# A change to a kernel

A Trainium2 kernel in raw Bass. Each change is traced through the code before it is run; then its result is given, and at the end why.

## The inputs

From the reference program:

~~~python
D_MODEL = 1024
BATCH = 1
SEQ = 256
DEPTH = 2
HEAD_DIM = 64
MOBA_HEADS = 8
MOBA_BLOCK = 256
MOBA_TOPK = 3
SB_HEADS = 8
MLA_HEADS = 8
MLA_Q_LORA = 256
MLA_KV_LORA = 128
MLA_NOPE = 64
MLA_ROPE = 32
MLA_V = 64
MLA_QK = MLA_NOPE + MLA_ROPE
ROPE_THETA = 500000.0
PARTIAL_ROT = HEAD_DIM // 4
Q_BLOCK = 128
D_FF = 2816
N_BRANCH = 3
BRANCH_W = 512
N_SUB = 3
EPS = 1e-6
MOBA_W = MOBA_HEADS * HEAD_DIM
SB_W = SB_HEADS * HEAD_DIM
SPLIT_1 = 3 * MOBA_W
SPLIT_2 = SPLIT_1 + 3 * SB_W
SPLIT_3 = SPLIT_2 + MLA_Q_LORA
SPLIT_4 = SPLIT_3 + MLA_KV_LORA
SPLIT_5 = SPLIT_4 + MLA_ROPE
N_IN = SPLIT_5 + N_BRANCH * D_MODEL
ROPE_THETA_2 = 10000.0
NORM_EPS = 1e-6
BIG = 1e9
NSA_HEADS = 8
NSA_KV_GROUPS = 2
NSA_HEADS_PER_GROUP = NSA_HEADS // NSA_KV_GROUPS
CMP_BLOCK = 32
CMP_STRIDE = 16
CMP_HIDDEN = 256
SLC_BLOCK = 64
SLC_TOPK = 16
WINDOW = 512
NSA_WIDTH = NSA_HEADS * HEAD_DIM
NSA_KV_WIDTH = NSA_KV_GROUPS * HEAD_DIM
DIFF_HEADS = 4
DIFF_QK_WIDTH = DIFF_HEADS * 2 * HEAD_DIM
def setup_inputs(seed=0):
    out = dict(first_inputs(seed))
    for name, value in second_inputs(seed + 1).items():
        if name != "x":
            out[name + "_2"] = value
    return out
def setup_inputs(seed=0):
    import zlib
    import numpy as np
    out = dict(_drawn_inputs(seed))
    spreads = {}
    factors = {'mla_q_norm': 4.281,
     'cmp_pos_k_2': 25.289,
     'cmp_k_w2_2': 2.675,
     'cmp_pos_v_2': 5.178,
     'diff_lq1_2': 4.712,
     'diff_lk1_2': 8.0,
     'diff_lq2_2': 3.483,
     'diff_lk2_2': 8.0,
     'diff_subln_2': 4.208,
     'sgu_norm_2': 8.0,
     'b_merge_2': 8.0,
     'sgu_b_2': 3.443,
     'ffn_norm_2': 2.92}
    for name, (base, spread) in spreads.items():
        noise = np.random.default_rng([zlib.crc32(name.encode()), seed]).standard_normal(out[name].shape)
        drawn = base * np.exp(spread * noise) if base else spread * noise
        out[name] = __import__('jax').numpy.asarray(drawn.astype(out[name].dtype))
    for name, factor in factors.items():
        out[name] = (out[name] * factor).astype(out[name].dtype)
    return out
~~~

## The kernel

This version passes the check below. Parts that the changes do not touch are left out, as marked.

~~~python
import math
from collections import Counter
from contextlib import ExitStack, contextmanager
import numpy as np
import concourse.bass as bass
from concourse import mybir
F32 = mybir.dt.float32
F32R = mybir.dt.float32r
I32 = mybir.dt.int32
ALU = mybir.AluOpType
ACT = mybir.ActivationFunctionType
AX = mybir.AxisListType
P = 128
S = 256
D = 1024
KD = D // P
DEPTH = 2
# ... lines 18 to 21 left out
TW = 2048
RING = 3
# ... lines 24 to 35 left out
ADA_PER_SUB = 24
ADA_UNITS = DEPTH * 3 * ADA_PER_SUB
# ... lines 38 to 66 left out
LAYER1 = {
# ... lines 68 to 95 left out
    "tile_used": 75, "ug_ready": 1, "vq_ready": 1, "vr_ready": 1, "vs_ready": 1, "vsum_ready": 1, "wt_ready":
# ... lines 97 to 107 left out
class Tally:
    def __init__(self, eng, sems):
        self.eng, self.sems, self.n, self.loops = eng, sems, Counter(), []
# ... lines 111 to 116 left out
    def counts(self, name):
        self.n[name] += 1
        return self.sems[name], UNIT.get(name, 1)
    def next(self, name, k=1):
        self.n[name] += k
        return self.sems[name], self.value(name, self.n[name])
    def nth(self, name, n):
        assert n >= 1, (name, n)
        return self.sems[name], self.value(name, n)
    @contextmanager
    def loop(self, count, per):
        before = Counter(self.n)
        with self.eng.Fori(0, count) as turn:
            self.loops.append((turn, per))
            yield turn
            self.loops.pop()
        for name in set(self.n) | set(per):
            made = self.n[name] - before[name]
            assert made in (0, per.get(name, 0)), (name, made)
            if made or not self.loops:
                self.n[name] = before[name] + per.get(name, 0) * count
def build(nc, w, ada, xin, cin, posin, const_in, block1_in, par1_in, block2_in, norms2_in, final_in, out):
    ctx = ExitStack()
    with ctx:
        def sb(name, shape, dt=F32):
            return ctx.enter_context(nc.sbuf_tensor(name, [P] + list(shape), dt))
        raw = sb("raw", [RING, TW])
        whi = sb("whi", [RING, TW], F32R)
# ... lines 145 to 152 left out
        ff = sb("ff", [4, S])
        adat = sb("adat", [2, D])
        cact = sb("cact", [D])
        merged = sb("merged", [KD, S])
        set_a = sb("set_a", [20, S])
        set_b = sb("set_b", [12, S])
        bufA = sb("bufA", [2, 384])
        bufB = sb("bufB", [2, 384])
# ... lines 161 to 163 left out
        tables2 = sb("tables2", [2, S])
        const = sb("const", [N_CONST])
        blk = sb("blk", [max(N_BLOCK1, N_BLOCK2)])
        par1_all = sb("par1_all", [DEPTH * N_PAR1])
        par1 = sb("par1", [N_PAR1])
        norms2_all = sb("norms2_all", [DEPTH * 16])
# ... lines 170 to 175 left out
        modc = sb("modc", [3, 24])
# ... lines 177 to 189 left out
        ps = ctx.enter_context(nc.psum_tensor("ps", [P, 8, 512], F32))
        def c(name, rows=P):
            a, b = CONSTS[name]
            return const[0:rows, a:b]
# ... lines 194 to 205 left out
        g_row = set_b[:, 4:8, :].rearrange("p c s -> p (c s)")
        h32 = merged
        H_BANK = (6, 7, 0, 1)
        final_row = adat[:, 0, :]
        ident = c("ident")
        stat = ps[:, 6, :].rearrange("p (c s) -> p c s", c=2)
        names = ["raw_full0", "raw_full1", "raw_full2", "hi_ready", "lo_ready", "tile_used",
                 "ada_full0", "ada_full1", "ada_used", "c_ready", "block1_over", "gt_ready", "first_used",
# ... lines 214 to 222 left out
                 "ct_ready", "ct_out", "rstd_ready", "vsum_ready", "ug_ready", "vr_ready", "oh_ready", "ol_ready",
                 "vs_ready", "sg_ready", "gh_pre", "gh_ready", "gl_ready", "lam_pre", "lam_exp",
                 "ang_ready", "tab_ready", "mix_done", "part_ready",
                 "xb32_ready", "hx_ready", "vq_ready", "odt_ready", "wt_ready"]
# ... lines 227 to 233 stand in the diff
        s_blk1 = ctx.enter_context(nc.semaphore("s_blk1"))
        s_blk2 = ctx.enter_context(nc.semaphore("s_blk2"))
        s_fnorm = ctx.enter_context(nc.semaphore("s_fnorm"))
        s_final = ctx.enter_context(nc.semaphore("s_final"))
        s_out = ctx.enter_context(nc.semaphore("s_out"))
        block = ctx.enter_context(nc.Block())
# ... lines 240 to 244 left out
        vb = set_b[:, 8:12, :].rearrange("p (t c) s -> p t (c s)", t=2)
        vm = set_a[:, 16:20, :].rearrange("p (t c) s -> p t (c s)", t=2)
        def q_sb(h, lo, hi):
            return set_b[64 * (h % 2):64 * (h % 2) + 64, h // 2, lo:hi]
        def k_sb(h, lo, hi):
            return set_b[64 * (h % 2):64 * (h % 2) + 64, 4 + h // 2, lo:hi]
# ... lines 251 to 254 left out
        pos_in = bufC[:, 0, 0:S].bitcast(I32)
        cq_raw = set_a[:, 12:15, :]
        kr = merged[64:96, 7, :]
        gs = ff[:, :, :]
        a32 = ff[:, 2:4, :]
        gate_sum = set_b[:, 0:2, :]
        up_sum = set_b[:, 2:4, :]
# ... lines 262 to 270 left out
        pcT = merged[0:N_CMP, :, :].rearrange("p a (b t) -> p (a b) t", b=2)
# ... lines 272 to 274 left out
        u_act = set_a[:, 0:4, :]
        vg = set_a[:, 4:8, :].rearrange("p (t c) s -> p t (c s)", t=2)
        hid = bufC[0:32, 0, 0:256]
# ... lines 278 to 288 stand in the diff
                self.turns, self.values, self.pair_units = turns, values, pair_units
                self.rows, self.double_turn, self.fused = rows, double_turn, fused
        def head_values(v, h, kb):
# ... lines 292 to 298 left out
                       lambda u: (64 * (u // 2 % 2), 64 * (u // 2 % 2) + 64), True)
        diff = Instance(q_sb, k_sb, 8, HD ** -0.5, 4, lambda u, kb: vb[:, kb, 128 * u:128 * u + 128], 1,
                        lambda u: (0, 128), False, fused=True)
# ... lines 302 to 314 stand in the diff
                    sp.wait_ge(sems["lo_ready"], turn * RING + j + 1)
                    sp.dma_start(raw[:, j, :], w[bass.ds(turn * RING + (RING + j), 1), :, :]
                                 .rearrange("a p n -> p (a n)")).then_inc(sems[f"raw_full{j}"], 16)
            for i in range(4):
                t, at = i // 2, slice(i % 2 * 512, i % 2 * 512 + 512)
                sp.wait_ge(s_final, i + 1)
                sp.dma_start(out[:, t, at], res[:, t, at]).then_inc(s_out, 16)
            sp.wait_ge(s_out, 64)
        @block.tensor
        def _(pe):
            T = Tally(pe, sems)
# ... lines 326 to 328 left out
            def blocks(out_ap, pairs, start=True, stop=True, skip=False):
                last = None
                for i, (sh, sl, mh, ml) in enumerate(pairs):
# ... lines 332 to 336 left out
            def tile():
                slot = T.n["lo_ready"] % RING
# ... lines 339 to 349 left out
            def features(bank, slot, width=256, nk=KD, chunks=2):
                if fresh_h[0]:
                    for k in range(KD):
                        pe.wait_ge(*T.next("h_ready"))
                        for i in range(chunks):
                            col = k * width + i * P
                            last = blocks(ps[:, bank, i * S:(i + 1) * S],
                                          [(whi[:, slot, col:col + P], wlo[:, slot, col:col + P],
# ... lines 358 to 361 left out
                for i in range(chunks):
                    last = blocks(ps[:, bank, i * S:(i + 1) * S],
                                  [(whi[:, slot, k * width + i * P:k * width + (i + 1) * P],
# ... lines 365 to 367 left out
            def tokens(bank, slot):
                for t in range(2):
                    last = blocks(ps[:, bank, t * S:(t + 1) * S],
                                  [(hhi[:, k, t * P:(t + 1) * P], hlo[:, k, t * P:(t + 1) * P],
                                    whi[:, slot, k * S:(k + 1) * S], wlo[:, slot, k * S:(k + 1) * S])
# ... lines 373 to 378 left out
                last.then_inc(*T.counts("tile_used"))
# ... lines 380 to 511 left out
                last.then_inc(*T.counts("tile_used"))
# ... lines 513 to 515 left out
            def output_projection(gate=None):
                def rows(slot, lower, c, t):
                    return blocks(ps[:, 2 * t + c, :],
                                  [(hhi[:, 4 * lower + k, t * P:(t + 1) * P], hlo[:, 4 * lower + k, t * P:(t + 1) * P],
                                    whi[:, slot, k * 512:(k + 1) * 512], wlo[:, slot, k * 512:(k + 1) * 512])
# ... lines 521 to 525 left out
                    rows(slot, 0, c_, 1).then_inc(*T.counts("tile_used"))
# ... lines 527 to 534 left out
                    rows(slot, 1, c_, 1).then_inc(*T.counts("tile_used"))
                turn_rows()
            def features_wide(bank, slot):
                order = [(i, k) for k in range(KD) for i in range(2)] if fresh_h[0] else \
                    [(i, k) for i in range(2) for k in range(KD)]
                for i, k in order:
# ... lines 541 to 543 left out
                    mm(ps[:, bank + i, :].rearrange("p (a s) -> p a s", a=2), whi[:, slot, col:col + P],
# ... lines 545 to 556 left out
                    features_wide(bank, slot).then_inc(*T.counts("tile_used"))
            def down(parity, first=False, end=False, gate=None):
# ... lines 559 to 562 left out
                for c_ in range(2):
                    for t in range(2):
                        last = blocks(ps[:, 2 * t + c_, :],
                                      [(yhi[:, parity, cc, t * P:(t + 1) * P], ylo[:, parity, cc, t * P:(t + 1) * P],
                                        whi[:, slot, cc * D + c_ * 512:cc * D + (c_ + 1) * 512],
                                        wlo[:, slot, cc * D + c_ * 512:cc * D + (c_ + 1) * 512]) for cc in range(2)],
# ... lines 569 to 571 left out
                last.then_inc(*T.counts("tile_used"))
            def ffn(gate=None):
# ... lines 574 to 576 left out
                with T.loop((NJ - 3) // 2, FFN_BODY):
                    for parity in (1, 0):
                        gate_up()
                        down(parity)
                gate_up()
                down(1)
# ... lines 583 to 595 stand in the diff
                        pe.wait_ge(*T.nth("pj_out", T.n["fills"] - 1))
                        rotate(c1("perm_moba"), set_a[:, 2 * i - 2:2 * i, :], ps[:, 6, :])
                project("tokens")
                pe.wait_ge(*T.nth("pj_out", T.n["fills"] - 1))
# ... lines 600 to 603 left out
                def beside_moba(s):
                    if s < 4:
                        project("features")
                    elif s < 6:
                        project("tokens")
                    elif s == 6:
                        project("features")
                    elif s == 7:
                        slot = tile()
                        features(open_fill(), slot, width=128, chunks=1).then_inc(*T.counts("tile_used"))
# ... lines 614 to 617 left out
                def beside_sticks(s):
                    if s == 0:
                        slot = tile()
                        bank = open_fill()
                        blocks(ps[0:96, bank, 0:S], [(whi[:, slot, k * 96:(k + 1) * 96],
                                                      wlo[:, slot, k * 96:(k + 1) * 96],
                                                      hhi[:, k, :], hlo[:, k, :]) for k in range(KD)])\
                            .then_inc(*T.counts("tile_used"))
# ... lines 626 to 632 left out
                    elif s in (1, 3, 6, 7):
# ... lines 634 to 636 left out
                    elif s == 2:
                        slot = tile()
                        wait_h(3)
                        for i in range(4):
                            bank = open_fill()
                            for j in range(2):
                                col = (2 * i + j) * MLA_QK
                                last = blocks(ps[0:96, bank, j * S:(j + 1) * S],
                                              [(whi[:, slot, k * 768 + col:k * 768 + col + MLA_QK],
# ... lines 646 to 648 left out
                            last.then_inc(*T.counts("tile_used" if i == 3 else "part_ready"))
                        pe.wait_ge(*T.nth("pj_out", T.n["fills"] - 4))
                        rotate(c1("perm_mla")[64:96, 64:128], kr, ps[64:128, 6, 0:S])
                    elif s == 4:
                        slot = tile()
                        for i in range(4):
                            bank = open_fill()
                            for j in range(2):
                                col = (2 * i + j) * P
                                last = blocks(ps[:, bank, j * S:(j + 1) * S],
                                              [(whi[:, slot, col:col + P], wlo[:, slot, col:col + P],
# ... lines 660 to 670 left out
                            last.then_inc(*T.counts("tile_used" if t == 1 else "part_ready"))
# ... lines 672 to 697 left out
            with T.loop(DEPTH, LAYER2) as layer:
                pe.wait_ge(s_blk2, layer * 16 + 16)
# ... lines 700 to 711 left out
                    tokens(open_fill(), slot).then_inc(*T.counts("tile_used"))
# ... lines 713 to 715 left out
                features(open_fill(), slot, width=128, chunks=1).then_inc(*T.counts("tile_used"))
# ... lines 717 to 734 left out
                        last.then_inc(*T.counts("tile_used"))
# ... lines 736 to 838 left out
        def _(act):
            T = Tally(act, sems)
            A = nc.scalar.activation
            def split_high():
                k = T.n["hi_ready"]
                slot = k % RING
                act.wait_ge(*T.next(f"raw_full{slot}"))
                if k - (RING - 1) >= 1:
                    act.wait_ge(*T.nth("tile_used", k - (RING - 1)))
                A(whi[:, slot, :], raw[:, slot, :], ACT.Copy).then_inc(*T.counts("hi_ready"))
            def split_ahead():
                if T.n["hi_ready"] < T.n["tile_used"] + RING:
# ... lines 851 to 854 left out
                    act.wait_ge(*T.next("tile_used"))
                else:
                    T.n["tile_used"] += 1
# ... lines 858 to 860 left out
            def take(dst, scale=1.0, rows=P):
                A(dst, taken(rows).rearrange("p (a s) -> p a s", a=2) if len(dst.shape) == 3 else taken(rows),
                  ACT.Copy, scale=scale).then_inc(*T.counts("pj_out"))
# ... lines 864 to 901 left out
            def unit_rows(order):
                for t, c_ in order:
                    x_square(t, c_)
                    if (t, c_) == (0, 1):
                        row_root(x_sums, 0, 2, r_x, T.counts("x_rms"))
                row_root(x_sums, 1, 3, r_x, T.counts("x_rms"), "xsq_ready")
                act.drain()
                A(unit_x[:, 1, side(0)], x[:, 1, side(0)], ACT.Copy, scale=r_x[:, 1:2]).then_inc(*T.counts("u1_ready"))
# ... lines 910 to 937 left out
            def pair_taken(dst, n_units):
                T.n["o_ready"] += n_units
                act.wait_ge(*T.nth("o_ready", T.n["o_ready"]))
                A(dst, ps[:, 3, 0:S], ACT.Copy).then_inc(*T.counts("yhi_ready"))
# ... lines 942 to 949 left out
            def turned(ins, u, o0):
# ... lines 951 to 954 left out
                A(bufC[:, u % 2, :], ps[:, bank, 0:384], ACT.Copy).then_inc(*T.counts("pt_ready"))
# ... lines 956 to 970 left out
            def sticks(n, beside):
                r0, o0 = T.n["r_ready"], T.n["o_ready"]
                for s in range(HEADS + 3):
                    split_ahead()
                    if 2 <= s <= HEADS + 1:
# ... lines 976 to 979 left out
                        A(bufC[:, u % 2, :], bufA[:, u % 2, :], ACT.Exp).then_inc(*T.counts("w_ready"))
# ... lines 981 to 1014 left out
            def merged_part(half):
                act.wait_ge(*T.nth("m_free", T.n["gates"] // 2 - 1 + half))
                A(hhi[:, 4 * half:4 * half + 4, :], merged[:, 4 * half:4 * half + 4, :], ACT.Copy, scale=0.5)\
# ... lines 1018 to 1030 left out
            def last_tile_done(more):
                if more is None:
                    split_ahead()
                else:
                    with act.If(more):
                        split_ahead()
            def ffn(plain, more=None):
                def gate_up():
# ... lines 1039 to 1041 left out
                    A(gate_sum, ps[:, 4:6, S:2 * S], ACT.Copy).then_inc(*T.counts("gb_ready"))
# ... lines 1043 to 1045 left out
                    act.wait_ge(*T.next("tile_used"))
                    A(up_sum, ps[:, 6:8, S:2 * S], ACT.Copy).then_inc(*T.counts("ub_ready"))
# ... lines 1048 to 1050 left out
                with T.loop((NJ - 3) // 2, FFN_BODY):
                    for _ in range(2):
                        gate_up()
                        tile_done(False)
                gate_up()
                use_ln_exp()
                last_tile_done(more)
# ... lines 1058 to 1078 stand in the diff
                    tile_done()
                    take(set_a[:, 2 * i:2 * i + 2, :])
                for i in range(2):
                    tile_done()
                    take(va[:, :, i * S:(i + 1) * S])
                def beside_moba(s):
# ... lines 1085 to 1087 left out
                    if s < 4:
                        take(set_b[:, 2 * s:2 * s + 2, :], scale=HD ** -0.5 if s < 2 else 1.0)
                    elif s < 6:
                        take(vb[:, :, (s - 4) * S:(s - 3) * S])
                    elif s == 6:
                        take(cq_raw[:, 0:2, :])
                    else:
                        A(cq_raw[:, 2, :], taken()[:, 0:S], ACT.Copy).then_inc(*T.counts("pj_out"))
                attend(moba, 0, beside_moba)
                def beside_sticks(s):
                    if s == 0:
# ... lines 1099 to 1102 left out
                        A(kr, ps[64:96, 4 + T.n["pj_out"] % 2, 0:S], ACT.Copy).then_inc(*T.counts("pj_out"))
                        for i in range(3):
                            act.wait_ge(*T.next("t2_ready"))
                            A(smallhi[:, i * S:(i + 1) * S], set_a[:, 4 + i, :], ACT.Copy)\
                                .then_inc(*T.counts("hh_ready"))
                    elif s in (1, 3, 5, 6, 7, 8):
                        merge_step({1: 0, 3: 1, 5: 2, 6: 0, 7: 1, 8: 2}[s], 0, s // 6, True)
                    elif s == 2:
# ... lines 1111 to 1116 left out
                    elif s == 4:
# ... lines 1118 to 1136 left out
            with T.loop(DEPTH, LAYER2) as layer:
                sublayer_begin(norms2[:, 0:8])
                act.wait_ge(s_blk2, layer * 16 + 16)
# ... lines 1140 to 1164 left out
                def aux(dst, src):
                    act.wait_ge(*T.next("aux_ready"))
                    A(dst, src, ACT.Copy).then_inc(*T.counts("aux_out"))
# ... lines 1168 to 1171 left out
                for kind in range(2):
                    act.wait_ge(*T.next("xb32_ready"))
                    A(smallhi[:, 0:480], xb32, ACT.Copy).then_inc(*T.counts("hx_ready"))
# ... lines 1175 to 1188 left out
                A(merged[0:N_CMP, :, :].rearrange("p a b -> p (a b)"), ps[0:N_CMP, 0:4, :].rearrange("p a b -> p (a b)"),
                  ACT.Copy).then_inc(*T.counts("ct_out"))
# ... lines 1191 to 1231 left out
                for half in range(2):
                    for k in range(3):
                        merge_step(k, 1, half)
                    if half == 0:
                        act.wait_ge(*T.next("gh_pre"))
                        A(yhi[:, 0, :, :], set_b[:, 0:4, :], ACT.Copy).then_inc(*T.counts("gh_ready"))
# ... lines 1238 to 1241 left out
                ffn(True, layer < DEPTH - 1)
        @block.vector
        def _(v):
            T = Tally(v, sems)
            tt, ts, stt = nc.vector.tensor_tensor, nc.vector.tensor_scalar, nc.vector.scalar_tensor_tensor
# ... lines 1247 to 1253 left out
            def split_low():
                slot = T.n["lo_ready"] % RING
                v.wait_ge(*T.next("hi_ready"))
                tt(wlo[:, slot, :], raw[:, slot, :], whi[:, slot, :].bitcast(F32), ALU.subtract)\
                    .then_inc(*T.counts("lo_ready"))
            def tile_done(wait=True):
                if T.n["lo_ready"] < T.n["tile_used"] + RING:
                    split_low()
                if wait:
                    v.wait_ge(*T.next("tile_used"))
                else:
                    T.n["tile_used"] += 1
            def ada_unit(out_ap):
                slot = T.n["ada_used"] % 2
                v.wait_ge(*T.next(f"ada_full{slot}"))
                nc.vector.tensor_tensor_reduce(adat[:, slot, :], adat[:, slot, :], cact[:, :], 1.0, 0.0,
                                               ALU.mult, ALU.add, out_ap).then_inc(*T.counts("ada_used"))
            def shift_scale(s):
                v.drain()
                tt(modf[:, s, 0:16], modc[:, s, 0:16], p1("ada_b", 24 * s, 16), ALU.add)
                v.drain()
                stt(out=modf[:, s, 8:16], in0=modf[:, s, 8:16], scalar=1.0, in1=p1("norm_pre", 8 * s, 8),
                    op0=ALU.add, op1=ALU.mult)
                v.drain()
            def gate_of(s, weight):
                v.drain()
                tt(modf[:, s, 16:24], modc[:, s, 16:24], p1("ada_b", 24 * s + 16, 8), ALU.add)
                v.drain()
                stt(out=modf[:, s, 16:24], in0=modf[:, s, 16:24], scalar=1.0, in1=p1("norm_post", 8 * s, 8),
                    op0=ALU.add, op1=ALU.mult)
                if weight != 1.0:
                    v.drain()
                    ts(modf[:, s, 16:24], modf[:, s, 16:24], weight, None, ALU.mult)
# ... lines 1287 to 1294 left out
            def add_result(t, ready):
                v.drain()
                v.wait_ge(*T.next(ready))
                for c_ in range(2):
                    last = stt(out=x[:, t, side(c_)], in0=res[:, t, side(c_)], scalar=r_res[:, t:t + 1],
                               in1=x[:, t, side(c_)], op0=ALU.mult, op1=ALU.add)
                    if (t, c_) != (1, 1):
                        last.then_inc(*T.counts("x_ready"))
            def add_plain(t, c_, done):
                v.wait_ge(*T.next(done))
# ... lines 1305 to 1315 stand in the diff
                    ts(unit_x[:, t, side(c_)], x[:, t, side(c_)], r_x[:, t:t + 1], None, ALU.mult)\
                        .then_inc(*T.counts("u_ready"))
            def take_gate():
                v.wait_ge(*T.next("grow_out"))
                nc.vector.tensor_copy(g_row, ps[:, 4:6, :].rearrange("p b s -> p (b s)"))
            def sublayer_end(plain, dones):
                if plain:
                    for i, (t, c_) in enumerate(((0, 0), (1, 0), (0, 1), (1, 1))):
                        add_plain(t, c_, dones[i])
                else:
                    for name in dones:
                        T.n[name] += 1
                    v.drain()
                    gated(0, 0)
                    gated(1, 0)
                    gated(0, 1)
# ... lines 1332 to 1337 stand in the diff
                    v.wait_ge(*T.next("t2_ready"))
                    nc.vector.tensor_copy(hhi[:, m, :], h32[:, m, :])
                    v.drain()
                    tt(hlo[:, m, :], h32[:, m, :], hhi[:, m, :].bitcast(F32), ALU.subtract)\
                        .then_inc(*T.counts("h_ready"))
                split_low()
# ... lines 1344 to 1347 left out
            def rope(dst, src, rot, cos, sin, scratch):
# ... lines 1349 to 1352 left out
                tt(dst, dst, scratch, ALU.add).then_inc(*T.counts("rope_done"))
                v.drain()
            rot6 = ps[:, 6, :].rearrange("p (c s) -> p c s", c=2)
            def masks(ins, u, e0):
# ... lines 1357 to 1361 left out
                for i, (a, b, m) in enumerate(((0, 128, c("negmask")[:, 128:256]), (128, 384, c("negmask")))):
                    last = nc.vector.tensor_tensor_reduce(bufA[:, u % 2, a:b], ps[:, bank, a:b], m, -ins.scale, 3e38,
                                                          ALU.add, ALU.min, nmax[:, u % 2, i:i + 1])
                last.then_inc(*T.counts("sm_ready"))
            def norms(ins, u, factor):
# ... lines 1367 to 1373 left out
                elif ins.fused and u % 2:
                    ts(r, r, lam[:, 4:5], None, ALU.mult)
                    v.drain()
                for i, (a, b) in enumerate(((0, 128), (128, 384))):
                    if ins.fused and u % 2:
                        last = stt(out=bufB[:, 0, a:b], in0=bufB[:, 1, a:b], scalar=r[:, i:i + 1],
                                   in1=bufB[:, 0, a:b], op0=ALU.mult, op1=ALU.add)
                    else:
                        last = ts(bufB[:, u % 2, a:b], bufB[:, u % 2, a:b], r[:, i:i + 1], None, ALU.mult)
                if not ins.fused or u % 2:
                    last.then_inc(*T.counts("p_ready"))
            def pair_low(n, pair):
                v.wait_ge(*T.next("yhi_ready"))
                tt(ylo[:, n % 2, pair, :], ps[:, 3, 0:S],
                   yhi[:, n % 2, pair, :].bitcast(F32), ALU.subtract).then_inc(*T.counts("y_ready"))
# ... lines 1389 to 1404 left out
            def sticks(n, beside):
                w0 = T.n["w_ready"]
                for s in range(HEADS + 3):
# ... lines 1408 to 1419 left out
                    if 1 <= s <= HEADS:
                        u = s - 1
                        v.wait_ge(*T.next("l_ready"))
                        stt(out=bufB[:, u % 2, :], in0=bufA[:, u % 2, :], scalar=0.0, in1=bufB[:, u % 2, :],
                            op0=ALU.max, op1=ALU.add).then_inc(*T.counts("sp_ready"))
# ... lines 1425 to 1429 left out
            def merge_step(k, n, half, later=False):
# ... lines 1431 to 1443 left out
                else:
                    stt(out=gs[:, :, :], in0=gs[:, :, :], scalar=1.0, in1=branch, op0=ALU.add, op1=ALU.mult)
                    v.drain()
                    tt(m, m, gs[:, :, :], ALU.add).then_inc(*T.counts("m_free"))
# ... lines 1448 to 1474 left out
            def last_tile_done(more):
                if more is None:
                    split_low()
                else:
                    apart()
                    with v.If(more):
                        split_low()
            def ffn(ada_units=0, ada_if=None, after=lambda: None, more=None, plain=False):
                chunk = [0]
                modulations = modc[:, :, :].rearrange("p a b -> p (a b)")
# ... lines 1485 to 1487 left out
                def ada(step, turn=None, count=ada_units):
# ... lines 1489 to 1501 left out
                    else:
                        apart()
                        with v.If(ada_if):
                            units()
                def gate_up():
# ... lines 1507 to 1509 left out
                    tt(gate_sum, gate_sum, ps[:, 4:6, 0:S], ALU.add).then_inc(*T.counts("ga_ready"))
# ... lines 1511 to 1513 left out
                    tt(up_sum, up_sum, ps[:, 6:8, 0:S], ALU.add).then_inc(*T.counts("ua_ready"))
# ... lines 1515 to 1522 left out
                    tt(ylo[:, parity, 0:2, :], a32, yhi[:, parity, 0:2, :].bitcast(F32), ALU.subtract)\
# ... lines 1524 to 1526 left out
                ada(0)
                gate_up()
                tile_done(False)
                ada(1)
                extra = {3: ADA_BESIDE_1, 2: ADA_BESIDE_2, 0: {}}[ada_units]
                with T.loop((NJ - 3) // 2, {**FFN_BODY, **extra}) as turn:
                    for i in range(2):
                        gate_up()
                        tile_done(False)
                        ada(2 + i, turn)
                after()
                gate_up()
                last_tile_done(more)
                T.n["tile_used"] += 1
                ada(10, count=2)
                if not plain:
# ... lines 1543 to 1586 stand in the diff
            with T.loop(DEPTH, LAYER1) as layer:
                nc.vector.tensor_copy(par1[:, :], par1_all[:, bass.ds(layer * N_PAR1, N_PAR1)])
                shift_scale(0)
                new_gain()
                ts(gate_b[:, 0:24], p1("b_gate"), 0.5, None, ALU.mult)
# ... lines 1592 to 1597 stand in the diff
                        rope(set_a[:, 2 * i - 2:2 * i, :], set_a[:, 2 * i - 2:2 * i, :], rot6, over(cos1, 2),
                             over(sin1, 2), rstd[:, :, :])
                tile_done(False)
                rope(set_a[:, 6:8, :], set_a[:, 6:8, :], rot6, over(cos1, 2), over(sin1, 2), rstd[:, :, :])
# ... lines 1602 to 1612 left out
                def beside_sticks(s):
                    if s == 0:
# ... lines 1615 to 1618 left out
                        for i in range(3):
                            g = p1("q_norm", i, 1) if i < 2 else p1("kv_norm")
                            stt(out=set_a[:, 4 + i, :], in0=cq_raw[:, i, :], scalar=g, in1=rstd[:, i // 2, :],
                                op0=ALU.mult, op1=ALU.mult).then_inc(*T.counts("t2_ready"))
                        v.drain()
                        for i in range(3):
                            v.wait_ge(*T.next("hh_ready"))
                            tt(smalllo[:, i * S:(i + 1) * S], set_a[:, 4 + i, :],
                               smallhi[:, i * S:(i + 1) * S].bitcast(F32), ALU.subtract)\
                                .then_inc(*T.counts("h_ready"))
                    elif s in (1, 3, 5, 6, 7, 8):
# ... lines 1630 to 1632 left out
                    elif s == 2:
# ... lines 1634 to 1638 left out
                    elif s == 4:
# ... lines 1640 to 1654 left out
                ffn(ada_units=2, ada_if=layer < DEPTH - 1, after=lambda: (gate_of(2, 0.5), new_gate()))
            v.nop().then_inc(*T.counts("block1_over"))
            v.wait_ge(*T.next("tab_ready"))
            cos2, sin2 = tables2[:, 0, :], tables2[:, 1, :]
            with T.loop(DEPTH, LAYER2) as layer:
                nc.vector.tensor_copy(norms2[:, :], norms2_all[:, bass.ds(layer * 16, 16)])
                nc.vector.tensor_copy(lam[:, 6:8], c("lam_init")[:, bass.ds(layer * 2, 2)])
# ... lines 1662 to 1664 left out
                v.wait_ge(s_blk2, layer * 16 + 16)
# ... lines 1666 to 1717 left out
                tt(l15, l15, over(cml[:, 0, :], N_CMP, 2), ALU.subtract).then_inc(*T.counts("cs_ready"))
# ... lines 1719 to 1734 left out
                def beside_nsa(s):
                    if s in (3, 5, 7, 9):
                        q_ = set_b[:, s - 3:s - 1, :]
# ... lines 1738 to 1743 left out
                def beside_diff(s):
# ... lines 1745 to 1747 left out
                    elif s < 10:
# ... lines 1749 to 1751 left out
                tt(rsum[:, 0, :], esum[:, :, 0], esum[:, :, 1], ALU.add).then_inc(*T.counts("vsum_ready"))
                T.n["sq_ready"] += 2
                split_low()
# ... lines 1755 to 1760 left out
                for t in range(2):
                    last = ts(vg[:, t, :], vg[:, t, :], rsum[:, 0, t:t + 1], None, ALU.mult)
                last.then_inc(*T.counts("vs_ready"))
                for i in range(4):
                    v.wait_ge(*T.next("oh_ready"))
                    last = stt(out=ylo[:, 1, i, :], in0=odt[:, i, :], scalar=lam[:, 5:6],
                               in1=yhi[:, 1, i, :].bitcast(F32), op0=ALU.mult, op1=ALU.subtract)
# ... lines 1768 to 1770 left out
                for g in range(4):
                    stt(out=set_b[:, g, :].rearrange("p (n t) -> p n t", n=2),
                        in0=sg[:, g, :].rearrange("p (n t) -> p n t", n=2), scalar=c2("sgu_norm")[:, g:g + 1],
                        in1=over(c2("sgu_b")[:, g * P:(g + 1) * P], 2), op0=ALU.mult, op1=ALU.add)
                v.drain()
                v.wait_ge(*T.next("ug_ready"))
                tt(set_b[:, 0:4, :], set_b[:, 0:4, :], u_act, ALU.mult).then_inc(*T.counts("gh_pre"))
                v.drain()
                for half in range(2):
                    for k in range(3):
                        merge_step(k, 1, half)
                    if half == 0:
                        v.wait_ge(*T.next("gh_ready"))
                        tt(ylo[:, 0, :, :], set_b[:, 0:4, :], yhi[:, 0, :, :].bitcast(F32), ALU.subtract)\
# ... lines 1785 to 1789 left out
                ffn(more=layer < DEPTH - 1, plain=True)
            v.drain()
            v.wait_ge(s_fnorm, 16)
            v.wait_ge(*T.nth("u1_ready", T.n["u_ready"] // 3))
            for t in range(2):
                for c_ in range(2):
# ... lines 1796 to 1809 stand in the diff
                    g.dma_start(adat[:, i, :], ada[bass.ds(turn * 2 + (18 + i), 1), :, :]
                                .rearrange("a p n -> p (a n)")).then_inc(sems[f"ada_full{i}"], 16)
            g.wait_ge(sems["ada_used"], ADA_UNITS - 16)
            g.dma_start(final_row, final_in.partition_broadcast(P)).then_inc(s_fnorm, 16)
            g.wait_ge(sems["block1_over"], 1)
            for l in range(DEPTH):
                if l:
                    g.wait_ge(sems["mix_done"], l)
# ... lines 1818 to 1820 left out
                g.affine_select(out=wt, in_=wt, compare_op=ALU.is_ge, fill=0.0, base=0, pattern=[[0, 4], [1, P]],
                                channel_multiplier=-1).then_inc(sems["wt_ready"], 1)
PI2 = (6.28125, 2029.0 / 2 ** 20, 2 * math.pi - 6.28125 - 2029.0 / 2 ** 20)
ROUND = 1.5 * 2.0 ** 23
def constants():
# ... lines 1826 to 1832 left out
    put(c, CONSTS, "inv1024", 1.0 / D)
# ... lines 1834 to 1843 left out
    put(c, CONSTS, "invf", inv[i % half][:, None])
    put(c, CONSTS, "rsign", np.where(i % HD < half, -1.0, 1.0)[:, None])
    put(c, CONSTS, "lam_init", np.array([v for l in range(DEPTH)
                                         for v in (0.8 - 0.6 * math.exp(-0.3 * l), 1 - (0.8 - 0.6 * math.exp(-0.3 * l)))]))
# ... lines 1848 to 1855 left out
    def rotation(n_rot, size, start):
        h = n_rot // 2
        fr = np.power(f(500000.0), -np.arange(0, n_rot, 2, dtype=f) / f(n_rot)).astype(f)
        ang = (np.arange(S, dtype=f)[:, None] * fr[None, :]).astype(f)
        cos, sin = np.cos(ang).astype(f).T, np.sin(ang).astype(f).T
# ... lines 1861 to 1953 left out
def kernel(**inputs):
# ... lines 1955 to 1958 left out
    ada = inp["ada_w"].reshape(DEPTH, D, 3 * ADA_PER_SUB, P).transpose(0, 2, 3, 1).reshape(ADA_UNITS, P, D)
# ... lines 1960 to 1991 left out
~~~

## The check

Each version is built for the chip and then run in the instruction-level simulator with its race detector on. The run must end, and the outputs must be finite and agree with the reference within bounds. A version can fail by a data race, a semaphore race, a deadlock, NaN or inf, wrong values, a read of memory that it has not written, or a refusal by the build. The simulator fills memory that was never written with NaN and refuses most reads of bytes that still belong to an earlier tile. The race detector takes semaphore waits and drains, with what follows from them, as order. Queue order serves between TensorE's matmuls and transposes, except in the row-tile case below; on another engine it does not order a compute instruction's write after an earlier compute instruction's read, whatever the distance. It also counts as data races, when nothing orders them, two engines on one PSUM bank and 32-partition quadrant, reads included; two matmuls from different row tiles of one tiling mode into one bank and quadrant; and two Pool instructions in which different Q7 cores both read or both write the same 16 partitions, the cores being counted from each operand's start partition. A wait on an engine's compute instruction covers its earlier compute instructions. Most reads of SBUF or PSUM bytes last written under another tensor's name are refused, padding included.

## Change 1, to the kernel above

~~~diff
--- before.py
+++ after.py
@@ -227,7 +227,7 @@
         sems = {n: ctx.enter_context(nc.semaphore(n)) for n in names}
         s_load = ctx.enter_context(nc.semaphore("s_load"))
         s_x = ctx.enter_context(nc.semaphore("s_x"))
-        s_first = [ctx.enter_context(nc.semaphore(f"s_first{i}")) for i in range(4)]
+        s_first = [ctx.enter_context(nc.semaphore(f"s_first{i}")) for i in range(16)]
         s_c = ctx.enter_context(nc.semaphore("s_c"))
         s_const = ctx.enter_context(nc.semaphore("s_const"))
         s_pos = ctx.enter_context(nc.semaphore("s_pos"))
@@ -278,11 +278,12 @@
         gT = bufC[0:32, 1, 0:256]
         xb32 = bufA[:, :, :].rearrange("p a b -> p (a b)")[:, 0:480]
         cmpl = bufB[:, 0, 0:240]
-        first_ada = [raw[:, i // 2, (i % 2) * D:(i % 2 + 1) * D] for i in range(6)]
+        first_ada = [raw[:, 1 + i // 2, (i % 2) * D:(i % 2 + 1) * D] for i in range(4)]
         first_ada += [t.rearrange("p a s -> p (a s)") for t in
-                      (set_b[:, 0:4, :], set_b[:, 4:8, :], set_b[:, 8:12, :], set_a[:, 8:12, :], set_a[:, 12:16, :],
-                       set_a[:, 16:20, :], merged[:, 0:4, :], merged[:, 4:8, :], ff[:, :, :])]
-        first_ada += [adat[:, 1, :]]
+                      (set_b[:, 0:4, :], set_b[:, 4:8, :], set_b[:, 8:12, :], set_a[:, 16:20, :],
+                       merged[:, 0:4, :], merged[:, 4:8, :], ff[:, :, :])]
+        first_ada += [adat[:, 0, :], adat[:, 1, :]]
+        first_ada += [first_ada[2], first_ada[3], first_ada[4]]
         class Instance:
             def __init__(self, q, k, units, scale, turns, values, pair_units, rows, double_turn, fused=False):
                 self.q, self.k, self.units, self.scale = q, k, units, scale
@@ -302,13 +303,16 @@
         @block.sync
         def _(sp):
             sp.dma_start(cact[:, :], cin.partition_broadcast(P)).then_inc(s_c, 16)
-            for i in range(0, 4):
-                sp.dma_start(first_ada[i], ada[i]).then_inc(s_first[i // 4], 16)
-            sp.dma_start(x[:, :, :], xin).then_inc(s_x, 16)
-            for i in range(8, 12):
-                sp.dma_start(first_ada[i], ada[i]).then_inc(s_first[i // 4], 16)
-            for j in range(RING):
-                sp.wait_ge(sems["first_used"], 2 * j + 2)
+            for i in (0, 3):
+                sp.dma_start(first_ada[i], ada[i]).then_inc(s_first[i], 16)
+            sp.dma_start(raw[:, 0, :], w[0]).then_inc(sems["raw_full0"], 16)
+            for i in (6, 9, 12):
+                sp.dma_start(first_ada[i], ada[i]).then_inc(s_first[i], 16)
+            for i in (13, 14, 15):
+                sp.wait_ge(sems["first_used"], i - 10)
+                sp.dma_start(first_ada[i], ada[i]).then_inc(s_first[i], 16)
+            for j, used in ((1, 2), (2, 15)):
+                sp.wait_ge(sems["first_used"], used)
                 sp.dma_start(raw[:, j, :], w[j]).then_inc(sems[f"raw_full{j}"], 16)
             with sp.Fori(0, N_TILES // RING - 1) as turn:
                 for j in range(RING):
@@ -583,13 +587,13 @@
                 down(0, end=True, gate=gate)
                 turn_rows()
             pe.wait_ge(s_const, 16)
-            pe.wait_ge(s_blk1, 32)
             turn_rows()
             with T.loop(DEPTH, LAYER1):
                 fresh_h[0] = True
                 ffn(0)
                 fresh_h[0] = True
                 free6[0] = None
+                pe.wait_ge(s_blk1, 32)
                 for i in range(4):
                     project("features")
                     if i:
@@ -1058,21 +1062,24 @@
                 T.n["tile_used"] += 1
                 last_tile_done(more)
                 sublayer_end(plain, ("bank_done", "bank_done", "bank_done", "tile_used"))
-            act.dma_start(pos_in, posin.partition_broadcast(P)).then_inc(s_pos, 16)
             act.dma_start(const[:, :], const_in).then_inc(s_const, 16)
-            for i in (*range(4, 8), *range(12, 16)):
-                act.dma_start(first_ada[i], ada[i]).then_inc(s_first[i // 4], 16)
+            for i in (1, 2, 4, 5, 7, 8, 10, 11):
+                act.dma_start(first_ada[i], ada[i]).then_inc(s_first[i], 16)
             act.wait_ge(s_const, 16)
             act.wait_ge(s_c, 16)
             A(cact[:, :], cact[:, :], ACT.Silu).then_inc(*T.counts("c_ready"))
-            act.wait_ge(*T.next("ang_ready"))
-            A(tables2[:, :, :], tables2[:, :, :], ACT.Sin).then_inc(*T.counts("tab_ready"))
             use_ln_exp()
             unit_rows(((0, 0), (1, 0), (0, 1)))
             split_high()
-            split_high()
-            with T.loop(DEPTH, LAYER1):
+            act.wait_ge(*T.next("ang_ready"))
+            A(tables2[:, :, :], tables2[:, :, :], ACT.Sin).then_inc(*T.counts("tab_ready"))
+            T.n["hi_ready"] += 1
+            T.n["raw_full1"] += 1
+            with T.loop(DEPTH, LAYER1) as layer:
                 sublayer_begin(modf[:, 0, 8:16], modf[:, 0, 0:8])
+                with act.If(layer < 1):
+                    act.wait_ge(sems["raw_full1"], 16)
+                    A(whi[:, 1, :], raw[:, 1, :], ACT.Copy).then_inc(sems["hi_ready"], 1)
                 ffn(False)
                 sublayer_begin(modf[:, 1, 8:16], modf[:, 1, 0:8])
                 for i in range(4):
@@ -1305,11 +1312,12 @@
                 last = tt(x[:, t, side(c_)], x[:, t, side(c_)], ps[:, 2 * t + c_, :], ALU.add)
                 if (t, c_) != (1, 1):
                     last.then_inc(*T.counts("x_ready"))
-            def unit_rows():
+            def square_last():
                 v.drain()
                 last = x[:, 1, side(1)]
                 nc.vector.tensor_tensor_reduce(res[:, 1, side(1)], last, last, 1.0, 0.0, ALU.mult, ALU.add,
                                                x_sums[:, 1, 1:2]).then_inc(*T.counts("xsq_ready"))
+            def unit_rows():
                 for t, c_ in ((0, 0), (0, 1), (1, 1)):
                     if (t, c_) != (0, 1):
                         v.wait_ge(*T.next("x_rms"))
@@ -1332,6 +1340,7 @@
                     add_result(0, "ga_rms")
                     gated(1, 1)
                     add_result(1, "gb_rms")
+                square_last()
                 unit_rows()
             def sublayer_begin():
                 for m in range(KD):
@@ -1543,44 +1552,20 @@
                     take_gate()
                 sublayer_end(plain, ("bank_done", "bank_done", "bank_done", "tile_used"))
             v.wait_ge(s_const, 16)
-            v.wait_ge(s_pos, 16)
-            posf, ang, kf = bufA[:, 0, 0:S], bufA[:, 1, 0:S], bufB[:, 0, 0:S]
-            nc.vector.tensor_copy(posf, pos_in[:, :])
-            v.drain()
-            ts(ang, posf, c("invf"), None, ALU.mult)
-            v.drain()
-            for i, quarter in enumerate((0.25, 0.0)):
-                ts(kf, ang, 1.0 / (2 * math.pi), quarter, ALU.mult, ALU.add)
-                v.drain()
-                ts(kf, kf, ROUND, ROUND, ALU.add, ALU.subtract)
-                v.drain()
-                r = tables2[:, i, :]
-                stt(out=r, in0=kf, scalar=-PI2[0], in1=ang, op0=ALU.mult, op1=ALU.add)
-                v.drain()
-                stt(out=r, in0=kf, scalar=-PI2[1], in1=r, op0=ALU.mult, op1=ALU.add)
-                v.drain()
-                stt(out=r, in0=kf, scalar=-PI2[2], in1=r, op0=ALU.mult, op1=ALU.add)
-                v.drain()
-                if i == 0:
-                    ts(r, r, math.pi / 2, None, ALU.add)
-                else:
-                    ts(r, r, c("rsign"), None, ALU.mult)
-                v.drain()
-                last = ts(r, r, -3.1415925, 3.1415925, ALU.max, ALU.min)
-            last.then_inc(*T.counts("ang_ready"))
             v.wait_ge(*T.next("c_ready"))
             for i in range(16):
-                if i % 4 == 0:
-                    v.wait_ge(s_first[i // 4], 64)
-                if i == 4:
+                v.wait_ge(s_first[i], 16)
+                nc.vector.tensor_tensor_reduce(first_ada[i], first_ada[i], cact[:, :], 1.0, 0.0, ALU.mult, ALU.add,
+                                               modc[:, 0, i:i + 1]).then_inc(*T.counts("first_used"))
+                if i == 3:
                     v.wait_ge(s_x, 16)
                     for j in range(3):
                         v.nop().then_inc(*T.counts("x_ready"))
-                nc.vector.tensor_tensor_reduce(first_ada[i], first_ada[i], cact[:, :], 1.0, 0.0, ALU.mult, ALU.add,
-                                               modc[:, 0, i:i + 1]).then_inc(*T.counts("first_used"))
-            unit_rows()
-            split_low()
-            v.wait_ge(s_blk1, 32)
+                    square_last()
+                elif i == 9:
+                    split_low()
+                elif i == 11:
+                    unit_rows()
             v.wait_ge(s_load, 16 * N_LOADS)
             cos1, sin1 = tables[:, 0, :], tables[:, 1, :]
             cosm, sinm = tables[64:96, 2, :], tables[64:96, 3, :]
@@ -1592,6 +1577,7 @@
                 sublayer_begin()
                 ffn(ada_units=3, after=lambda: (gate_of(0, 0.5), new_gate(), shift_scale(1), new_gain()))
                 sublayer_begin()
+                v.wait_ge(s_blk1, 32)
                 for i in range(4):
                     tile_done(False)
                     if i:
@@ -1796,14 +1782,48 @@
                     tt(res[:, t, side(c_)], unit_x[:, t, side(c_)], final_row[:, side(c_)], ALU.mult).then_inc(s_final, 1)
         @block.gpsimd
         def _(g):
+            g.dma_start(x[:, :, :], xin).then_inc(s_x, 16)
+            g.dma_start(pos_in, posin.partition_broadcast(P)).then_inc(s_pos, 16)
             g.dma_start(par1_all[:, :], par1_in).then_inc(s_load, 16)
             g.dma_start(norms2_all[:, :], norms2_in[:, 0:16 * DEPTH]).then_inc(s_load, 16)
+            g.wait_ge(s_const, 16)
+            g.wait_ge(s_pos, 16)
+            posf, ang, kf, part_ = bufA[:, 0, 0:S], bufA[:, 1, 0:S], bufB[:, 0, 0:S], bufB[:, 1, 0:S]
+            g.tensor_copy(posf, pos_in[:, :])
+            g.drain()
+            g.tensor_scalar(ang, posf, c("invf"), None, ALU.mult)
+            g.drain()
+            for i, quarter in enumerate((0.25, 0.0)):
+                g.tensor_scalar(kf, ang, 1.0 / (2 * math.pi), quarter, ALU.mult, ALU.add)
+                g.drain()
+                g.tensor_scalar(kf, kf, ROUND, ROUND, ALU.add, ALU.subtract)
+                g.drain()
+                r = tables2[:, i, :]
+                g.tensor_scalar(part_, kf, -PI2[0], None, ALU.mult)
+                g.drain()
+                g.tensor_tensor(r, ang, part_, ALU.add)
+                g.drain()
+                g.tensor_scalar(part_, kf, -PI2[1], None, ALU.mult)
+                g.drain()
+                g.tensor_tensor(r, r, part_, ALU.add)
+                g.drain()
+                g.tensor_scalar(part_, kf, -PI2[2], None, ALU.mult)
+                g.drain()
+                g.tensor_tensor(r, r, part_, ALU.add)
+                g.drain()
+                if i == 0:
+                    g.tensor_scalar(r, r, math.pi / 2, None, ALU.add)
+                else:
+                    g.tensor_scalar(r, r, c("rsign"), None, ALU.mult)
+                g.drain()
+                last = g.tensor_scalar(r, r, -3.1415925, 3.1415925, ALU.max, ALU.min)
+            last.then_inc(sems["ang_ready"], 1)
+            g.wait_ge(sems["first_used"], 16)
+            for i in range(2):
+                g.dma_start(adat[:, i, :], ada[16 + i]).then_inc(sems[f"ada_full{i}"], 16)
             g.dma_start(tables[:, :, :], block1_in[:, N_BLOCK1:N_BLOCK1 + 4 * S]
                         .rearrange("p (a s) -> p a s", a=4)).then_inc(s_blk1, 16)
             g.dma_start(blk[:, 0:N_BLOCK1], block1_in[:, 0:N_BLOCK1]).then_inc(s_blk1, 16)
-            g.wait_ge(sems["first_used"], 16)
-            for i in range(2):
-                g.dma_start(adat[:, i, :], ada[16 + i]).then_inc(sems[f"ada_full{i}"], 16)
             with g.Fori(0, (ADA_UNITS - 16) // 2 - 1) as turn:
                 for i in range(2):
                     g.wait_ge(sems["ada_used"], turn * 2 + i + 1)
~~~

### Trace

**1. The hunks in order.**
- Semaphores: `s_first` grows from 4 to 16.
- `first_ada`: 0–3 are the halves of `raw[:,1]` and `raw[:,2]`. 4, 5, 6 are `set_b` 0:4, 4:8, 8:12. 7 is `set_a` 16:20. 8 and 9 are `merged`, 10 is `ff`, 11 and 12 are `adat` 0 and 1. 13, 14, 15 reuse entries 2, 3, 4.
- Sync queue: loads 0, 3, `w[0]`, 6, 9, 12, then 13–15 and `raw` 1, 2 behind `first_used`.
- PE and Vector: the `s_blk1` wait moves inside the layer loop.
- ScalarE: eight loads; Sin after `unit_rows` and `split_high`; the second high split goes under `act.If(layer < 1)`.
- Vector: `square_last` is cut out of `unit_rows`; the angle block is removed; the first 16 reductions interleave other work.
- Pool: loads `x` and `pos_in`, computes the angles in `bufA`, `bufB`, `tables2`, then loads `adat`, `tables`, `blk`.

**2. List and coverage.** The list has 4+7+2+3 = 16 entries of 1024 floats each (4·256 for the set slices). Sync loads 0, 3, 6, 9, 12, 13, 14, 15 and ScalarE loads 1, 2, 4, 5, 7, 8, 10, 11. Every index is loaded once, with its own semaphore reaching 16, and Vector waits `s_first[i], 16`. No two of these in-flight DMAs share a count. Twelve more semaphores: the name list is 16 source lines, too short for the total to approach the 256 in the Trainium skill's overview page.

**3. Are buffers reloaded too early?** Entry 13 overwrites entry 2's bytes after `first_used` ≥ 3, so i=0,1,2 have completed, in-place write included. Entry 14 waits 4 (i=3 done) and entry 15 waits 5 (i=4 done). `w[1]` into `raw[:,1]` waits 2, so both halves are consumed. `w[2]` into `raw[:,2]` waits 15, so i=13 and i=14 are consumed. All increments come from Vector in its order. `adat` is reloaded by Pool after `first_used` ≥ 16, covering i=11 and 12. This closes.

**4. Can the prologue deadlock?** Vector waits `c_ready`, which needs only `s_const` and `s_c`. At i=3 it waits `s_x`, Pool's first DMA, posts three `x_ready` and `square_last` posts `xsq_ready`. ScalarE then runs `unit_rows` with all it needs, and `split_high`, whose `raw_full0` comes from `w[0]`, issued without a wait. At i=9 Vector's `split_low` waits `hi_ready` 1, which depends on nothing beyond i=3. At i=11 it waits two `x_rms`, already posted by then. Sync's wait for 15 holds `w[2]` and the loads behind it. Pool waits `s_const` and `s_pos`, then `first_used` 16. No cycle.

**5. Does early `unit_rows` write over a pending load?** The unit rows and `square_last` write `unit_x`, `res`, `x_sums` while entries 4–15 may be live. Their declarations, and the body of `x_square`, are left out. The old code already let ScalarE start squares with entries 4–15 outstanding, but `unit_x` and `res` from Vector came after all 16. `set_a` 8:16 leaves the list; no printed alias puts `unit_x` or `res` in the remaining buffers. `h32 = merged` is filled only after PE turns the unit rows; the Vector part follows i=11, past entries 8 and 9. No conflict can be shown.

**6. The deferred split.** The question is whether `hi_ready` still means slots in order. ScalarE has `T.n["hi_ready"] += 1` and `T.n["raw_full1"] += 1` before the loop, the totals the second `split_high` made. At run time value 1 is tile 0, and layer 0's If adds the second for `whi[:, 1]`. Layer 1 skips it, and 75 per layer carries on from 2. One hazard would be a split inside ScalarE's `sublayer_begin`, whose body is left out: it would post 2 for slot 2. The printed accounting does not need one. With used = k before the last two down tiles, high stands at k+2; two `last_tile_done(more)` make k+4 and used k+2, again two ahead, which is the state at loop entry. That fits a begin without a split but does not prove it.

**7. Waits around that split.** In layer 0 Vector's `sublayer_begin` first posts every `h_ready`, then `split_low` waits `hi_ready` 2. ScalarE reaches the If after serving `t2_ready`, and `raw_full1` 16 needs `first_used` ≥ 5 on the sync queue. The next load of `raw[:,1]` waits `lo_ready` 2, which follows this split through Vector, so no other increment can meet the wait for 16. `act.If` on a loop value is already used with `layer < DEPTH - 1`. Of the `lo_ready` counts PE's first tile needs only 1, posted at i=9. This closes without a cycle.

**8. The angle work on Pool.** Operands are SBUF only, from partition 0 on all 128, so each Q7 core keeps its own 16 partitions. `const` is covered by `s_const` and `pos_in` by `s_pos`. `scalar_tensor_tensor` is rewritten as `tensor_scalar` plus `tensor_tensor`. A drain stands between every dependent pair: `part_` is rewritten only after the drain following its read, and at i=1 `kf` is rewritten long after its last read drained. `last` posts `ang_ready`, covering earlier instructions; the i=0 half was drained too. The `-PI2` products keep the same two roundings, the first constants being short. `ROUND` needs an fp32 rounding between the two ops; GPSIMD's ordinary elementwise path computes in fp32, as the Trainium skill's GPSIMD page says.

**9. Who next uses `bufA`, `bufB`, `bufC`?** ScalarE waits `ang_ready` before the loop. Vector gets the order through `hi_ready` 2 in its first `sublayer_begin`, which ScalarE posts after that wait. Their printed attention uses come later. `tables2` is read by Sin after `ang_ready`, and Vector waits `tab_ready`. Sin now follows `use_ln_exp()`, whose body is left out; the skill's ScalarE page says a load is placed before every activation needing one, so a set switch costs time only.

**10. The moved `s_blk1` waits.** `tables` and `blk` post 32 in total, and both waits are for 32, so neither can see one load. PE's `rotate(c1("perm_moba"), …)` and Vector's `rope` come after them. The same `ffn` and `sublayer_begin` serve the second block with `norms2`, and their printed lines name neither `tables` nor `blk`. `s_load` is still waited for before the loop. In layer 1 the count stays 32. Pool issues these loads after `first_used` 16, with no dependence on the layer loop.

**11. `square_last` elsewhere.** `sublayer_end` calls `square_last()` then `unit_rows()`, the old sequence, drain included. In the prologue the drain comes first too, and `x` is covered by `s_x`. The final drain in `shift_scale(0)` orders `modc` before its read. Closed.

**12. Weighing.** No certain fault is found. The riskiest new access is the If's write of `whi[:, 1, :]` with a hand-made `hi_ready` increment; it closes by `T.n["hi_ready"] += 1` and Vector's wait for 2, subject to the unprinted `sublayer_begin`. Next is `unit_x` written during the loads, for which `set_a` 8:16 was given up. The forecast is a pass, the remaining doubt lying in those unseen bodies.

Verdict before the run: it passes the check (chance of passing: 80 in 100).

### Result

The version passed the check. It also gave the right result on a Trainium2 chip.

## Why change 1 passed

A near version failed with a data race:

~~~text
RaceCondition: Single-core race (core 0)
READ(raw) without proper synchronization with prior op WRITE(raw) that updates raw_full1 to 32, but this READ only waited on raw_full1 >= 16. The prior op is SDMA packets on HWDGE queue of SP (qSPDynamicHW) engines 0,1,2,3,4,5,6,7,8,9,10,11,12,13,14,15 (#13 on engine 0).
Prior Instruction I-95 :  SP DMACopy out=[dt.float32@raw_set+2048:[[6144, 128], [1, 2048]], R64[SP_bcreg0_lo:SP_bcreg0_hi]] in=[dt.float32@in_w_set:R[SP_tmp_93][[2048, 128], [1, 2048]], R64[SP_bcreg0_lo:SP_bcreg0_hi]] queue=qSPDynamicHW mode=Copy oob_is_err=True cce_op=AluOpType.bypass single_packet=False ant_dge_precooked=True  update:S[raw_full1]+=16
[cut]
~~~

From that version to this one:

~~~diff
--- before.py
+++ after.py
@@ -1075,4 +1075,5 @@
             A(tables2[:, :, :], tables2[:, :, :], ACT.Sin).then_inc(*T.counts("tab_ready"))
             T.n["hi_ready"] += 1
+            T.n["raw_full1"] += 1
             with T.loop(DEPTH, LAYER1) as layer:
                 sublayer_begin(modf[:, 0, 8:16], modf[:, 0, 0:8])
~~~

The place where the near version broke is ring slot 1. The second `split_high()` used to advance two tallies, `hi_ready` and `raw_full1`. The change replaces it with hand-written lines under `act.If(layer < 1)`: `act.wait_ge(sems["raw_full1"], 16)` and `.then_inc(sems["hi_ready"], 1)`. These bypass `Tally`, so `T.n["hi_ready"] += 1` and `T.n["raw_full1"] += 1` must restore both counts.

The near version lacks only the second line. `split_high` waits on `T.next(f"raw_full{slot}")`, so its first use for slot 1 would count one load and wait for 16, which the load of `w[1]` already meets. The message says so: the READ(raw) "only waited on raw_full1 >= 16", while the SP DMACopy I-95 raises it to 32. Its output offset 2048 is slot 1, since `TW = 2048`. The reader is not named; likely it is `split_high` on tile 4. With the line, that read waits for 32.

The rule comes from the message and the code: a read must be ordered behind the completion of its own load, here by its own wait for that count or through another engine's. The Trainium skill's DMA page agrees that only the full increment means the data has landed. On the other side, the reload of slot 1 waits for `lo_ready` 2, which follows the conditional split through `hi_ready` 2.

The chip run was right for this version; the near version on a chip is not run.

The trace in hindsight. Step 6 decided it: it named both tally lines as "the totals the second `split_high` made". Step 7 then closed the reload side. The trace never spelled out that the next slot 1 read must wait for 32, and step 12 credited only `T.n["hi_ready"] += 1`; the near version shows that `raw_full1` matters equally.

Step 2 is false in "the name list is 16 source lines": its printed and left-out lines number 15. Nothing else hangs on it. Step 6 is false in "75 per layer" for this loop: the printed line with `"tile_used": 75` also holds `ug_ready`, `vs_ready` and `vsum_ready`, which are counted only in the `LAYER2` loop, so the 75 is the second block's, and the first block's count is not printed. In step 11 the drain that orders `modc` before its read is the first of the three in `shift_scale`, not the final one.

Steps 5, 6, 7 and 9 leaned on left-out bodies: the declarations behind `unit_x`, ScalarE's `sublayer_begin`, and `use_ln_exp`. The pass settles for the simulator that no race, deadlock or wrong value arose there, and the chip's right result supports the values.

To carry over. When a counted helper call is replaced by a hand-written conditional wait and increment, check that every tally the helper advanced is advanced by hand, the load semaphore it waits on included, so that the next read of that ring slot waits for its own load.
